# A change to a kernel

A Trainium2 kernel in Tile. Each change is traced through the code before it is run; then its result is given, and at the end why.

## The inputs

From the reference program:

~~~python
D_MODEL = 1024
BATCH = 1
SEQ = 1024
DEPTH = 2
CHUNK = 64
N_A = DEPTH // 2
N_B = DEPTH - N_A
GMLP_BLOCK = 128
GATE_DIM = 2 * D_MODEL
A_GROUPS = 8
A_GROUP_DIM = GATE_DIM // A_GROUPS
B_HEADS = 8
QK_NOPE = 128
QK_ROPE = 64
V_HEAD = 128
Q_LORA = 384
KV_LORA = 256
ROPE_THETA = 10000.0
Q_BLOCK = 128
D_FF = 4 * D_MODEL
EPS = 1e-6
kernel_name = "yoco_gmlp_mla_sqrelu_trunk"
_drawn_inputs = setup_inputs
def setup_inputs(seed: int = 0) -> dict:
    key = jax.random.key(seed)
    ks = jax.random.split(key, 24)
    def nrm(k, shape, fan_in, mult=1.0):
        return jax.random.normal(k, shape, jnp.float32) * (mult * fan_in ** -0.5)
    def gain(k, shape):
        return 1.0 + 0.05 * jax.random.normal(k, shape, jnp.float32)
    x = jax.random.normal(ks[0], (BATCH, SEQ, D_MODEL), jnp.float32)
    offset = jax.random.randint(ks[1], (BATCH, 1), 0, 4096, dtype=jnp.int32)
    positions = offset + jnp.arange(SEQ, dtype=jnp.int32)[None, :]
    return {
        "x": x,
        "positions": positions,
        "norm_mix_g": gain(ks[2], (DEPTH, D_MODEL)),
        "norm_mlp_g": gain(ks[3], (DEPTH, D_MODEL)),
        "a_w_in": nrm(ks[4], (N_A, D_MODEL, 2 * GATE_DIM), D_MODEL),
        "a_ln_v_g": gain(ks[5], (N_A, GATE_DIM)),
        "a_ln_v_b": 0.02 * jax.random.normal(ks[6], (N_A, GATE_DIM), jnp.float32),
        "a_w_s": nrm(ks[7], (N_A, A_GROUPS, GMLP_BLOCK, GMLP_BLOCK), GMLP_BLOCK, 0.5),
        "a_b_s": 1.0 + 0.1 * jax.random.normal(ks[8], (N_A, A_GROUPS, GMLP_BLOCK), jnp.float32),
        "a_w_out": nrm(ks[9], (N_A, GATE_DIM, D_MODEL), GATE_DIM),
        "b_w_q_a": nrm(ks[10], (N_B, D_MODEL, Q_LORA), D_MODEL),
        "b_q_norm_g": gain(ks[11], (N_B, Q_LORA)),
        "b_w_q_b": nrm(ks[12], (N_B, Q_LORA, B_HEADS * (QK_NOPE + QK_ROPE)), Q_LORA),
        "b_w_o": nrm(ks[13], (N_B, B_HEADS * V_HEAD, D_MODEL), B_HEADS * V_HEAD),
        "kv_src_norm_g": gain(ks[14], (D_MODEL,)),
        "kv_w_a": nrm(ks[15], (D_MODEL, KV_LORA + QK_ROPE), D_MODEL),
        "kv_a_norm_g": gain(ks[16], (KV_LORA,)),
        "kv_w_b": nrm(ks[17], (KV_LORA, B_HEADS * (QK_NOPE + V_HEAD)), KV_LORA),
        "mlp_w1": nrm(ks[18], (DEPTH, D_MODEL, D_FF), D_MODEL),
        "mlp_w2": nrm(ks[19], (DEPTH, D_FF, D_MODEL), D_FF, 0.5),
        "final_norm_g": gain(ks[20], (D_MODEL,)),
    }
def setup_inputs(seed=0):
    import zlib
    import numpy as np
    out = dict(_drawn_inputs(seed))
    spreads = {}
    factors = {'a_ln_v_g': 4.544,
     'a_ln_v_b': 8.0,
     'b_q_norm_g': 8.0,
     'kv_src_norm_g': 5.178,
     'kv_a_norm_g': 5.189}
    for name, (base, spread) in spreads.items():
        noise = np.random.default_rng([zlib.crc32(name.encode()), seed]).standard_normal(out[name].shape)
        drawn = base * np.exp(spread * noise) if base else spread * noise
        out[name] = __import__('jax').numpy.asarray(drawn.astype(out[name].dtype))
    for name, factor in factors.items():
        out[name] = (out[name] * factor).astype(out[name].dtype)
    return out
~~~

## The kernel

This version passes the check below.

~~~python
import math
from contextlib import ExitStack
import concourse.bass as bass
import concourse.tile as tile
from concourse import mybir
from concourse.masks import make_identity
from concourse._compat import with_exitstack
F32 = mybir.dt.float32
F32R = mybir.dt.float32r
I32 = mybir.dt.int32
BF16 = mybir.dt.bfloat16
AF = mybir.ActivationFunctionType
ALU = mybir.AluOpType
AX = mybir.AxisListType
PSUM = bass.MemoryType.PSUM
DRAM = bass.MemoryType.DRAM
P = 128
S = 1024
D = 1024
NT = S // P
NK = D // P
GATE = 2 * D
GROUPS = 8
BLK = 128
H = 8
DN = 128
DR = 64
DV = 128
QL = 384
KVL = 256
DFF = 4 * D
EPS = 1e-6
THETA = 10000.0
CHUNK = 64
NEG = -3.0e38
N_SLOT = 31
N_W = 6
N_WR = 4
N_ST = 4
N_T2 = 7
def _inv_2pi_pieces(n):
    import numpy as np
    from fractions import Fraction
    pi = Fraction(314159265358979323846264338327950288419716939937510, 10 ** 50)
    rest = 1 / (2 * pi)
    out = []
    for _ in range(n):
        e = math.floor(math.log2(abs(float(rest))))
        q = Fraction(2) ** (e - 11)
        v = round(rest / q) * q
        out.append(float(v))
        rest -= v
    return out
@with_exitstack
def trunk_kernel(ctx: ExitStack, tc: tile.TileContext, ins, out):
    nc = tc.nc
    cpool = ctx.enter_context(tc.tile_pool(name="cpool", bufs=1))
    act = ctx.enter_context(tc.tile_pool(name="act", bufs=N_SLOT))
    wp = ctx.enter_context(tc.tile_pool(name="wp", bufs=N_W))
    wrp = ctx.enter_context(tc.tile_pool(name="wrp", bufs=N_WR))
    stp = ctx.enter_context(tc.tile_pool(name="stp", bufs=N_ST))
    t2p = ctx.enter_context(tc.tile_pool(name="t2p", bufs=N_T2))
    dpool = ctx.enter_context(tc.tile_pool(name="dpool", bufs=1, space=DRAM))
    psp = ctx.enter_context(tc.tile_pool(name="psp", bufs=8, space=PSUM))
    uid = [0]
    def nm(s):
        uid[0] += 1
        return f"{s}{uid[0]}"
    def slot(shape, dt, name):
        return act.tile(shape, dt, tag="s", name=nm(name))
    def wslot(shape, dt, name):
        return wp.tile(shape, dt, tag="w", name=nm(name))
    def t2(shape, name, dt=F32):
        return t2p.tile(shape, dt, tag="t2", name=nm(name))
    def ps(name):
        return psp.tile([P, 512], F32, tag="ps", name=nm(name))
    def flat(ap):
        return ap.rearrange("p a b -> p (a b)")
    tmp = t2([P, 2, P], "tmp0")
    make_identity(nc, tmp[:, 0])
    identr = cpool.tile([P, P], F32R, name="identr")
    nc.vector.tensor_copy(identr, tmp[:, 0])
    nc.vector.memset(tmp[:, 1], 1.0)
    onesr = cpool.tile([P, P], F32R, name="onesr")
    nc.vector.tensor_copy(onesr, tmp[:, 1])
    ident = identr.bitcast(F32)
    ones = onesr.bitcast(F32)
    rows = [
        ("mix0", ins["norm_mix_g"][0], 8), ("mix1", ins["norm_mix_g"][1], 8),
        ("mlp0", ins["norm_mlp_g"][0], 8), ("mlp1", ins["norm_mlp_g"][1], 8),
        ("lng", ins["a_ln_v_g"][0], 16), ("lnb", ins["a_ln_v_b"][0], 16),
        ("final", ins["final_norm_g"], 8), ("src", ins["kv_src_norm_g"], 8),
        ("qn", ins["b_q_norm_g"][0], 3), ("kvn", ins["kv_a_norm_g"], 2),
    ]
    nrow = sum(n for _, _, n in rows)
    gT = cpool.tile([P, nrow], F32, name="gT")
    gcol = {}
    r0 = 0
    for name, ap, n in rows:
        gcol[name] = r0
        r0 += n
    def load_gains(part):
        grow = t2([nrow, P], "grow")
        n0 = n1 = gcol[part[0][0]]
        for name, ap, n in part:
            nc.scalar.dma_start(grow[n1 - n0:n1 - n0 + n, :], ap.rearrange("(r p) -> r p", p=P))
            n1 += n
        gps = ps("gps")
        nc.tensor.transpose(gps[:, :n1 - n0], grow[:n1 - n0], ident[:n1 - n0, :n1 - n0])
        nc.vector.tensor_copy(gT[:, n0:n1], gps[:, :n1 - n0])
    xin = ins["x"].rearrange("o (t p) d -> (o t) p d", p=P)
    xt = []
    for t in range(4, NT):
        xx = slot([P, D], F32, "x")
        nc.sync.dma_start(xx, xin[t])
        xt.append(xx)
    load_gains(rows[:1])
    def gain(name, k):
        c = gcol[name] + k
        return gT[:, c:c + 1]
    def rsqrt(dst, src, mult, n):
        xx = cpool.tile([P, 8], F32, tag="rs_x", bufs=2, name=nm("rsx"))[:, :n]
        ii = cpool.tile([P, 8], I32, tag="rs_i", bufs=2, name=nm("rsi"))[:, :n]
        aa = cpool.tile([P, 8], F32, tag="rs_a", bufs=2, name=nm("rsa"))[:, :n]
        yy = cpool.tile([P, 8], F32, tag="rs_y", bufs=2, name=nm("rsy"))[:, :n]
        nc.vector.tensor_scalar(xx, src, mult, EPS, op0=ALU.mult, op1=ALU.add)
        nc.vector.tensor_scalar(ii, xx.bitcast(I32), 1, None, op0=ALU.logical_shift_right)
        nc.vector.tensor_scalar(yy.bitcast(I32), ii, -1.0, float(0x5F3759DF), op0=ALU.mult, op1=ALU.add)
        for it in range(3):
            nc.vector.scalar_tensor_tensor(aa, yy, -0.5, xx, op0=ALU.mult, op1=ALU.mult)
            nc.vector.tensor_tensor(aa, aa, yy, op=ALU.mult)
            nc.vector.scalar_tensor_tensor(dst if it == 2 else yy, aa, 1.5, yy, op0=ALU.add, op1=ALU.mult)
    def tok_sums(ssq, j, name):
        p = ps(name)
        for t in range(4):
            nc.tensor.matmul(p[:, t:t + 1], lhsT=ssq[:, (4 * j + t) * P:(4 * j + t + 1) * P], rhs=ones[:, 0:1],
                             start=True, stop=True)
        return p[:, 0:4]
    def bcast_rows(dst, col, j):
        pp = ps("bcp")
        for t in range(4):
            dg = cpool.tile([P, P], F32, tag="dg", bufs=2, name=nm("dg"))
            nc.scalar.mul(dg, ident, col[:, 4 * j + t:4 * j + t + 1])
            nc.tensor.matmul(pp[:, t * P:(t + 1) * P], lhsT=ones, rhs=dg, start=True, stop=True)
        nc.scalar.copy(dst[:, j * 512:(j + 1) * 512], pp)
    def split(hi, lo, src, eng=nc.vector):
        nc.scalar.copy(hi, src)
        eng.tensor_tensor(lo, src, hi.bitcast(F32), op=ALU.subtract)
    def split_gain(hi, lo, src, g):
        nc.scalar.mul(hi, src, g)
        nc.vector.scalar_tensor_tensor(lo, src, g, hi.bitcast(F32), op0=ALU.mult, op1=ALU.subtract)
    PASSES = ((0, 0), (0, 1), (1, 0))
    def quarter(raw):
        q = []
        for r in raw:
            x = [slot([P, 2, 512], F32R, "xq") for _ in range(2)]
            split(flat(x[0]), flat(x[1]), flat(r))
            q += [[part[:, p] for part in x] for p in range(2)]
        return q
    def tsum(dst, a, b):
        for x, y, z in zip(dst, a, b):
            nc.vector.tensor_tensor(flat(x), flat(y), flat(z), op=ALU.subtract)
    def w_piece(src):
        w = wslot([P, 2, 4, P], F32R, "w")
        split(w[:, 0], w[:, 1], src)
        return w
    newest = [None]
    def prod(o, w, xq, first):
        for p in range(4):
            for ip, (wi, xi) in enumerate(PASSES):
                mm = nc.tensor.matmul(o, lhsT=w[:, wi, p, :], rhs=xq[p][xi],
                                      start=first and p == 0 and ip == 0, stop=p == 3 and ip == 2,
                                      skip_group_check=True)
        newest[0] = mm.ins
    def load_rows(src, k_par, csl, pool=None):
        shape = [P, 4, csl.stop - csl.start]
        r = slot(shape, F32, "wr") if pool == "s" else wrp.tile(shape, F32, tag="wr", name=nm("wr"))
        nc.sync.dma_start(r, src[k_par][:, :, csl])
        return r
    def by_parity(w):
        return w.rearrange("(p i q) c -> i q p c", i=2, q=P)
    class Resident:
        def __init__(self, raw, flip):
            self.raw, self.flip = raw, flip
            self.B, self.X = None, {}
        def __getitem__(self, n):
            f, raw = self.flip, self.raw
            if n not in self.X:
                if n in (1, 2, 3):
                    self.X[n] = quarter(raw[{1: (0, f), 2: (1, f), 3: (1, 1 - f)}[n]])
                    return self.X[n]
                if self.B is None:
                    self.B = {(a, b): raw[(a, b ^ f)] for a in range(2) for b in range(2)}
                B = self.B
                if n == 5:
                    T1 = [slot([P, 2, 512], F32, "T1") for _ in range(2)]
                    tsum(T1, B[0, 1], B[0, 0])
                    B[0, 0] = T1
                elif n == 6:
                    tsum(B[0, 0], B[1, 1], B[0, 0])
                elif n == 7:
                    tsum(B[0, 1], B[1, 1], B[0, 1])
                elif n == 4:
                    tsum(B[0, 0], B[1, 0], B[0, 0])
                self.X[n] = quarter(B[0, 1] if n == 7 else B[0, 0])
            return self.X[n]
    def pair_block(X, R, finish):
        lo, hi = slice(0, P), slice(P, 2 * P)
        a, c = ps("a"), ps("c")
        A11, A21, A12, A22 = R[0][:, :, lo], R[0][:, :, hi], R[1][:, :, lo], R[1][:, :, hi]
        w1 = w_piece(A11)
        S1 = stp.tile([P, 4, P], F32, tag="st", name=nm("S1"))
        nc.vector.tensor_tensor(S1, A21, A22, op=ALU.add)
        S2 = stp.tile([P, 4, P], F32, tag="st", name=nm("S2"))
        nc.vector.tensor_tensor(S2, S1, A11, op=ALU.subtract)
        nc.vector.tensor_tensor(A21, A11, A21, op=ALU.subtract)
        prod(a, w1, X[1], True)
        yield 1
        o11 = t2([P, 512], "o11")
        nc.scalar.copy(o11, a)
        prod(c, w_piece(S1), X[5], True)
        yield 5
        o22 = t2([P, 512], "o22")
        nc.scalar.copy(o22, c)
        w6 = w_piece(S2)
        nc.vector.tensor_tensor(S2, A12, S2, op=ALU.subtract)
        prod(a, w6, X[6], False)
        yield 6
        o12 = t2([P, 512], "o12")
        nc.scalar.copy(o12, a)
        prod(c, w_piece(S2), X[3], False)
        yield 3
        nc.vector.tensor_tensor(o12, c, o12, op=ALU.add)
        finish(0, 1, o12, False)
        prod(a, w_piece(A21), X[7], False)
        yield 7
        nc.vector.tensor_tensor(o22, a, o22, op=ALU.add)
        finish(1, 1, o22, False)
        b = ps("b")
        prod(b, w_piece(A12), X[2], True)
        yield 2
        nc.vector.tensor_tensor(o11, b, o11, op=ALU.add)
        finish(0, 0, o11, False)
        prod(a, w_piece(A22), X[4], False)
        yield 4
        finish(1, 0, a, True)
    def run(g):
        for _ in g:
            pass
    def scratch(n, name):
        return dpool.tile([n, 2, 2, 2, P, 2, 512], F32, name=name)
    h_d = [scratch(1, f"h_d{i}")[0] for i in range(4)]
    class Seven:
        def __init__(self, nch, flip, name):
            self.d = dpool.tile([nch, 7, 2, P, 2, 512], F32, name=name)
            self.flip = flip
            self.got = {}
        def store(self, n, f, t):
            nc.sync.dma_start(self.d[f // 4, n - 1, f % 4 // 2][:, f % 2], t)
        def put(self, f, i, j, t):
            b = j ^ self.flip
            B = self.got.setdefault(f, {})
            B[i, b] = t
            if (i, b) != (0, 1):
                self.store({(0, 0): 1, (1, 0): 2, (1, 1): 3}[i, b], f, t)
            def minus(n, x, y, into=None):
                t = t2([P, 512], f"T{n}") if into is None else into
                nc.vector.tensor_tensor(t, x, y, op=ALU.subtract)
                self.store(n, f, t)
                B[n] = t
            if 5 not in B and (0, 0) in B and (0, 1) in B:
                minus(5, B[0, 1], B[0, 0], B[0, 1] if 7 in B else None)
            if 7 not in B and (0, 1) in B and (1, 1) in B:
                minus(7, B[1, 1], B[0, 1], B[0, 1] if 5 in B else None)
            if 6 not in B and 5 in B and 7 in B:
                minus(6, B[1, 1], B[5], B[1, 1])
            if 4 not in B and 6 in B and (1, 0) in B:
                minus(4, B[1, 0], B[6])
            if 4 in B:
                del self.got[f]
    y_q = [Seven(4, 1, f"y_d{i}") for i in range(2)]
    g_q = Seven(2, 1, "g_d")
    o_q = Seven(1, 1, "o_d")
    NF = DR // 2
    cosT = cpool.tile([P, NT, NF], F32, name="cosT")
    sinT = cpool.tile([P, NT, NF], F32, name="sinT")
    def rope_tables():
        import numpy as np
        pos = t2([NT, 2, P], "pos")
        pos_i = pos[:, 0].bitcast(I32)
        nc.sync.dma_start(pos_i, ins["positions"].rearrange("o (t p) -> (o t) p", p=P))
        nc.vector.tensor_copy(pos[:, 1], pos_i)
        pps = ps("pps")
        nc.tensor.transpose(pps[:, :NT], pos[:, 1], ident[:NT, :NT])
        posT = cpool.tile([P, NT], F32, name="posT")
        nc.vector.tensor_copy(posT, pps[:, :NT])
        invf = (THETA ** (-np.arange(0, DR, 2) / float(DR))).astype(np.float32)
        fr = slot([P, 4, NT * NF], F32, "rope_f")
        i2 = slot([P, 4, NT * NF], F32R, "rope_i")
        it, rr = i2[:, 0:2].bitcast(I32), i2[:, 2]
        ang, lo, acc, f = (fr[:, i] for i in range(4))
        invt = cpool.tile([P, NF], F32, name="invt")
        for j in range(NF):
            nc.gpsimd.memset(invt[:, j:j + 1], float(invf[j]))
        yield
        for t in range(NT):
            nc.gpsimd.tensor_scalar(ang[:, t * NF:(t + 1) * NF], invt, posT[:, t:t + 1], None, op0=ALU.mult)
        yield
        nc.vector.tensor_copy(rr, ang)
        hi = rr.bitcast(F32)
        nc.vector.tensor_tensor(lo, ang, hi, op=ALU.subtract)
        pieces = _inv_2pi_pieces(5)
        first = True
        for a, ps_ in ((hi, pieces[:5]), (lo, pieces[:4])):
            for c in ps_:
                nc.vector.tensor_scalar(it[:, 0], a, c, None, op0=ALU.mult)
                nc.vector.scalar_tensor_tensor(acc if first else f, a, c, it[:, 0], op0=ALU.mult, op1=ALU.subtract)
                if not first:
                    nc.vector.tensor_tensor(acc, acc, f, op=ALU.add)
                first = False
                yield
        nc.vector.tensor_copy(it[:, 0], acc)
        nc.vector.tensor_tensor(acc, acc, it[:, 0], op=ALU.subtract)
        yield
        def wrap(u):
            nc.vector.scalar_tensor_tensor(u, u, 0.5, u, op0=ALU.is_gt, op1=ALU.subtract)
            nc.vector.scalar_tensor_tensor(u, u, 0.5, u, op0=ALU.is_gt, op1=ALU.subtract)
        wrap(acc)
        nc.vector.tensor_scalar(f, acc, 0.25, None, op0=ALU.add)
        wrap(f)
        yield
        nc.scalar.activation(flat(sinT), acc, AF.Sin, scale=2.0 * math.pi)
        nc.scalar.activation(flat(cosT), f, AF.Sin, scale=2.0 * math.pi)
    def rope(dst, src, t0, nt, nh, eng=nc.vector):
        c = cosT[:, t0:t0 + nt, :].unsqueeze(2).broadcast_to([P, nt, nh, NF])
        s = sinT[:, t0:t0 + nt, :].unsqueeze(2).broadcast_to([P, nt, nh, NF])
        x1, x2 = src[:, :, :, 0:NF], src[:, :, :, NF:DR]
        for (p1, p2, op, d) in ((x1, x2, ALU.subtract, dst[:, :, :, 0:NF]), (x2, x1, ALU.add, dst[:, :, :, NF:DR])):
            tt = t2([P, 2, nt, nh, NF], "rt")
            eng.tensor_tensor(tt[:, 0], p1, c, op=ALU.mult)
            eng.tensor_tensor(tt[:, 1], p2, s, op=ALU.mult)
            eng.tensor_tensor(d, tt[:, 0], tt[:, 1], op=op)
    ssx = cpool.tile([P, NT], F32, name="ssx")
    rx = cpool.tile([P, NT], F32, name="rx")
    rbc = cpool.tile([P, S], F32, tag="rbc", name="rbc_u")
    raw0 = {}
    def x_norm(j, xt):
        for t in range(4):
            junk = t2([P, D], "junk", BF16)
            nc.scalar.activation(junk, xt[t], AF.Square, accum_out=ssx[:, 4 * j + t:4 * j + t + 1])
        rsqrt(rx[:, 4 * j:4 * j + 4], ssx[:, 4 * j:4 * j + 4], 1.0 / D, 4)
        bcast_rows(rbc, rx, j)
    def x_half(j, xt):
        for i in range(2):
            raw0[i, j] = [slot([P, 2, 512], F32, "xr") for _ in range(2)]
            for pp in range(2):
                keep = slot([P, 2, 512], F32, "xk")
                for p2 in range(2):
                    k = 2 * (2 * pp + p2) + i
                    pt = ps("xtp")
                    for t in range(4):
                        nc.tensor.transpose(pt[:, t * P:(t + 1) * P], xt[t][:, k * P:(k + 1) * P], ident)
                    nc.vector.scalar_tensor_tensor(raw0[i, j][pp][:, p2], pt, gain("mix0", k),
                                                   rbc[:, j * 512:(j + 1) * 512], op0=ALU.mult, op1=ALU.mult)
                    nc.scalar.copy(keep[:, p2], pt)
                nc.sync.dma_start(h_d[0][i, j, pp], keep)
    w_in = by_parity(ins["a_w_in"][0])
    def v_rows(g2, m, a):
        c0 = GATE + g2 * 512 + m * 256
        return load_rows(w_in, a, slice(c0, c0 + 256))
    R_v = {(m, a): v_rows(0, m, a) for a, m in ((0, 0),)}
    xt2 = []
    for t in range(4):
        xx = slot([P, D], F32, "x")
        nc.sync.dma_start(xx, xin[t])
        xt2.append(xx)
    R_v.update({(m, a): v_rows(0, m, a) for a, m in ((1, 0), (0, 1), (1, 1))})
    x_norm(1, xt)
    x_half(1, xt)
    X0 = Resident(raw0, 1)
    X0[1], X0[2]
    x_norm(0, xt2)
    x_half(0, xt2)
    v_d = dpool.tile([GROUPS, 2, P, 4, 256], F32, name="v_d")
    stats = cpool.tile([P, NT, GROUPS, 6], F32, name="stats")
    for g2 in range(GROUPS // 2):
        R = R_v if g2 == 0 else {(m, a): v_rows(g2, m, a) for a, m in ((0, 0), (1, 0), (0, 1), (1, 1))}
        def tok_prod(o, src, xq, first):
            w = [wslot([P, 4, 256], F32R, "wv") for _ in range(2)]
            split(w[0], w[1], src)
            for t in range(4):
                oo = o[t // 2][:, (t % 2) * 256:(t % 2 + 1) * 256]
                for p in range(4):
                    for ip, (wi, xi) in enumerate(((0, 0), (1, 0), (0, 1))):
                        nc.tensor.matmul(oo, lhsT=xq[p][xi][:, t * P:(t + 1) * P], rhs=w[wi][:, p, :],
                                         start=first and t % 2 == 0 and p == 0 and ip == 0,
                                         stop=p == 3 and ip == 2, skip_group_check=True)
        def bank(ap):
            return ap.rearrange("p (a b) -> p a b", b=256)
        def v_out(V, m, j, psum=None):
            for q in range(2):
                dst = V[:, 2 * q:2 * q + 2]
                nc.scalar.activation(dst, dst if psum is None else bank(psum[q]), AF.Gelu)
                for t in (2 * q, 2 * q + 1):
                    nc.vector.bn_stats(stats[:, 4 * j + t, 2 * g2 + m, :], V[:, t, :])
            nc.sync.dma_start(v_d[2 * g2 + m, j], V)
        a = [ps("va") for _ in range(2)]
        tok_prod(a, R[0, 0], X0[1], True)
        V11 = slot([P, 4, 256], F32, "V")
        for q in range(2):
            nc.scalar.copy(V11[:, 2 * q:2 * q + 2], bank(a[q]))
        b = [ps("vb") for _ in range(2)]
        tok_prod(b, R[0, 1], X0[2], True)
        for q in range(2):
            nc.vector.tensor_tensor(V11[:, 2 * q:2 * q + 2], bank(b[q]), V11[:, 2 * q:2 * q + 2], op=ALU.add)
        v_out(V11, 0, 1)
        S1 = wslot([P, 4, 256], F32, "vS1")
        nc.vector.tensor_tensor(S1, R[1, 0], R[1, 1], op=ALU.add)
        c = [ps("vc") for _ in range(2)]
        tok_prod(c, S1, X0[5], True)
        V22 = slot([P, 4, 256], F32, "V")
        for q in range(2):
            nc.scalar.copy(V22[:, 2 * q:2 * q + 2], bank(c[q]))
        nc.vector.tensor_tensor(S1, S1, R[0, 0], op=ALU.subtract)
        tok_prod(a, S1, X0[6], False)
        V12 = slot([P, 4, 256], F32, "V")
        for q in range(2):
            nc.scalar.copy(V12[:, 2 * q:2 * q + 2], bank(a[q]))
        nc.vector.tensor_tensor(R[0, 0], R[0, 0], R[1, 0], op=ALU.subtract)
        tok_prod(a, R[0, 0], X0[7], False)
        for q in range(2):
            nc.vector.tensor_tensor(V22[:, 2 * q:2 * q + 2], bank(a[q]), V22[:, 2 * q:2 * q + 2], op=ALU.add)
        v_out(V22, 1, 0)
        tok_prod(a, R[1, 1], X0[4], False)
        v_out(slot([P, 4, 256], F32, "V"), 1, 1, a)
        nc.vector.tensor_tensor(S1, R[0, 1], S1, op=ALU.subtract)
        tok_prod(c, S1, X0[3], False)
        for q in range(2):
            nc.vector.tensor_tensor(V12[:, 2 * q:2 * q + 2], bank(c[q]), V12[:, 2 * q:2 * q + 2], op=ALU.add)
        v_out(V12, 0, 0)
        if g2 == 0:
            load_gains(rows[1:])
    mv = cpool.tile([P, NT, 2], F32, name="mv")
    for t in range(NT):
        nc.vector.bn_aggr(mv[:, t, :], stats[:, t].rearrange("p g s -> p (g s)"))
    rstd = cpool.tile([P, NT], F32, name="rstd")
    rsqrt(rstd, mv[:, :, 1], 1.0, NT)
    nbias = cpool.tile([P, NT], F32, name="nbias")
    nc.vector.scalar_tensor_tensor(nbias, mv[:, :, 0], -1.0, rstd, op0=ALU.mult, op1=ALU.mult)
    def spatial(g):
        wsb = cpool.tile([P, 2, P], F32, tag="wsb", bufs=2, name=nm("wsb"))
        nc.sync.dma_start(wsb[:, 0], ins["a_w_s"][0, g])
        nc.sync.dma_start(wsb[:, 1], ins["a_b_s"][0, g:g + 1].broadcast_to([P, BLK]))
        nc.vector.memset(wsb[0:CHUNK, 0, CHUNK:BLK], 0.0)
        wps = ps("wsp")
        nc.tensor.transpose(wps[:, 0:P], wsb[:, 0], ident)
        wsT = cpool.tile([P, 2, P], F32R, tag="wsT", bufs=2, name=nm("wsT"))
        split(wsT[:, 0], wsT[:, 1], wps[:, 0:P])
        for part in range(2):
            nc.tensor.matmul(wps[:, P:2 * P], lhsT=onesr, rhs=wsT[:, part], start=part == 0, stop=part == 1)
        B2 = cpool.tile([P, 2, P], F32, tag="B2", bufs=2, name=nm("B2"))
        for m in range(2):
            nc.vector.scalar_tensor_tensor(B2[:, m, :], wps[:, P:2 * P], gain("lnb", 2 * g + m), wsb[:, 1],
                                           op0=ALU.mult, op1=ALU.add)
        return wsT, B2
    spat = [spatial(0)]
    for g in range(GROUPS):
        R = [load_rows(w_in, a, slice(g * 256, (g + 1) * 256)) for a in range(2)]
        wsT, B2 = spat.pop(0)
        if g + 1 < GROUPS:
            spat.append(spatial(g + 1))
        V = {}
        for j in range(2):
            v = slot([P, 4, 256], F32, "V")
            nc.sync.dma_start(v, v_d[g, j])
            for t in range(4):
                nc.scalar.activation(v[:, t, :], v[:, t, :], AF.Identity, bias=nbias[:, 4 * j + t:4 * j + t + 1],
                                     scale=rstd[:, 4 * j + t:4 * j + t + 1])
            V[j] = [v]
        def gate(m, b, u, in_psum):
            j = b ^ 1
            src, u = u, t2([P, 512], "u") if in_psum else u
            nc.scalar.activation(u, src, AF.Gelu)
            if len(V[j]) == 1:
                V[j] += [wslot([P, 4, 256], F32R, "vh") for _ in range(2)]
                split(V[j][1], V[j][2], V[j][0])
            vh = V[j][1:]
            sv = t2([P, 4, P], "sv")
            for q in range(2):
                pv = ps("svp")
                for t in range(2):
                    for vi in range(2):
                        nc.tensor.matmul(pv[:, t * 256:(t + 1) * 256], lhsT=vh[vi][:, 2 * q + t, m * P:(m + 1) * P], rhs=flat(wsT),
                                         start=vi == 0, stop=vi == 1)
                pv = pv.rearrange("p (t w b) -> p t w b", t=2, w=2)
                sq = sv[:, 2 * q:2 * q + 2]
                nc.vector.scalar_tensor_tensor(sq, pv[:, :, 1], gain("lng", 2 * g + m),
                                               B2[:, m, :].unsqueeze(1).broadcast_to([P, 2, P]),
                                               op0=ALU.mult, op1=ALU.add)
                nc.vector.scalar_tensor_tensor(sq, pv[:, :, 0], gain("lng", 2 * g + m), sq, op0=ALU.mult, op1=ALU.add)
            nc.vector.tensor_tensor(u, u, flat(sv), op=ALU.mult)
            g_q.put(g, m, j, u)
        run(pair_block(X0, R, gate))
    GIVES = {1: ((0, 0),), 2: ((0, 0),), 5: ((1, 1), (0, 1)), 6: ((0, 1),), 7: ((1, 1),), 4: ((1, 0),), 3: ((0, 1),)}
    def down(acc, y, wsrc, hprev, hnext, after, order=(1, 2, 5, 3, 6, 7, 4), rpool=("s", None), last=None,
             halves=False):
        waiting = []
        nch, flip = y.d.shape[0], y.flip
        chained = order.index(3) == order.index(5) + 1
        gives = dict(GIVES)
        if chained:
            gives[5] = ((1, 1),)
        ends = {c: max((order.index(n), n) for n in gives if c in gives[n])[1] for c in ((0, 0), (0, 1), (1, 0), (1, 1))}
        def load_acc(i, b):
            j = b ^ flip
            acc[i, j] = [slot([P, 2, 512], F32, "acc") for _ in range(2)]
            for pp in range(2):
                nc.sync.dma_start(acc[i, j][pp], hprev[i, j, pp])
        def flush():
            while waiting:
                after(*waiting.pop(0))
        lo, hi = slice(0, P), slice(P, 2 * P)
        for ch in range(nch):
            wk = by_parity(wsrc[ch * 1024:(ch + 1) * 1024])
            R = {}
            def loadQ(n):
                q = []
                for pp in range(2):
                    r = slot([P, 2, 512], F32, "yr")
                    nc.sync.dma_start(r, y.d[ch, n - 1, pp])
                    q.append(r)
                return q
            def loadR(m, a):
                R[m, a] = load_rows(wk, a, slice(m * 256, (m + 1) * 256), rpool[a])
            Q = {order[0]: loadQ(order[0])}
            for m in range(4):
                loadR(m, 0)
                if ch == 0 and m == 1:
                    load_acc(0, 0)
            Q[order[1]] = loadQ(order[1])
            for m in range(4):
                loadR(m, 1)
            if ch == 0:
                yield
            a = [ps("da") for _ in range(4)]
            S, c = {}, {}
            def put(i, b, m, src, final):
                j = b ^ flip
                x = acc[i, j][m // 2][:, m % 2]
                flush()
                if final and ch == nch - 1:
                    hn = t2([P, 512], "hn")
                    nc.vector.tensor_tensor(hn, src, x, op=ALU.add)
                    if hnext is not None:
                        nc.scalar.dma_start(hnext[i, j, m // 2][:, m % 2], hn)
                    waiting.append((i, j, m, hn, x))
                else:
                    nc.vector.tensor_tensor(x, src, x, op=ALU.add)
            def piece(n, m):
                A11, A21, A12, A22 = R[m, 0][:, :, lo], R[m, 0][:, :, hi], R[m, 1][:, :, lo], R[m, 1][:, :, hi]
                if n == 5:
                    S[m] = stp.tile([P, 4, P], F32, tag="st", name=nm("S"))
                    nc.vector.tensor_tensor(S[m], A21, A22, op=ALU.add)
                    w = w_piece(S[m])
                    nc.vector.tensor_tensor(S[m], S[m], A11, op=ALU.subtract)
                    return w
                if n == 3:
                    nc.vector.tensor_tensor(A21, A11, A21, op=ALU.subtract)
                    nc.vector.tensor_tensor(A11, A12, S[m], op=ALU.subtract)
                return w_piece({1: A11, 2: A12, 3: A11, 4: A22, 6: S.get(m), 7: A21}[n])
            for at, n in enumerate(order):
                xq = quarter(Q.pop(n))
                if at + 2 < len(order):
                    Q[order[at + 2]] = loadQ(order[at + 2])
                if halves and ch == nch - 1 and at == len(order) - 1:
                    ws = [piece(n, m) for m in range(4)]
                    for half in range(2):
                        sl = slice(half * 256, (half + 1) * 256)
                        for m in range(4):
                            for p in range(4):
                                for ip, (wi, xi) in enumerate(PASSES):
                                    nc.tensor.matmul(a[m][:, sl], lhsT=ws[m][:, wi, p, :], rhs=xq[p][xi][:, sl],
                                                     start=False, stop=p == 3 and ip == 2, skip_group_check=True)
                            flush()
                            x = acc[1, flip][m // 2][:, m % 2, sl]
                            hn = t2([P, 256], "hn")
                            nc.vector.tensor_tensor(hn, a[m][:, sl], x, op=ALU.add)
                            waiting.append((1, flip, m, hn, x, half))
                    break
                for m in range(4):
                    w = piece(n, m)
                    if n in (1, 6, 7, 4):
                        o = a[m]
                    elif n == 3 and chained:
                        o = c[m]
                    else:
                        o = c[m] = ps("dc")
                    prod(o, w, xq, n in (1, 2, 5) or (n == 3 and not chained))
                    for i, b in gives[n]:
                        put(i, b, m, o, ends[i, b] == n)
                    if last is not None and ch == nch - 1 and at == len(order) - 1 and m == 1:
                        last()
                yield
                if ch == 0 and at == 0:
                    load_acc(1, 1)
                    load_acc(0, 1)
                    load_acc(1, 0)
        flush()
    def squares(ssq, i, j, p, hn):
        sl = slice(j * 512, (j + 1) * 512)
        if (i, p) == (0, 0):
            nc.scalar.activation(ssq[:, sl], hn, AF.Square)
        else:
            sq = t2([P, 512], "sq")
            nc.scalar.activation(sq, hn, AF.Square)
            nc.gpsimd.tensor_tensor(ssq[:, sl], ssq[:, sl], sq, op=ALU.add)
    def collector(gname):
        ssq = cpool.tile([P, S], F32, tag="ssq", name=nm("ssq"))
        order = {}
        def after(i, j, p, hn, x):
            if gname is None:
                nc.scalar.copy(x, hn)
            else:
                nc.scalar.mul(x, hn, gain(gname, 2 * p + i))
            first = order.setdefault(j, (i, p))
            squares(ssq, *((0, j, 0) if first == (i, p) else (1, j, 1)), hn)
        return ssq, after
    class Factors:
        def __init__(self, ssq):
            self.ssq = ssq
            self.r = cpool.tile([P, NT], F32, tag="r", bufs=1, name=nm("r"))
            self.rb = cpool.tile([P, S], F32, tag="rbc", name=nm("rbc"))
        def sums(self, q):
            rsqrt(self.r[:, 4 * q:4 * q + 4], tok_sums(self.ssq, q, "tsum"), 1.0 / D, 4)
        def bcast(self, q):
            bcast_rows(self.rb, self.r, q)
    ssq1, after1 = collector("mlp0")
    fac1 = Factors(ssq1)
    raw1 = {}
    run(down(raw1, g_q, ins["a_w_out"][0], h_d[0], h_d[1], after1))
    def mlp(l, raw, fac, hprev, hnext, after, acc, between=iter(()), last=None, halves=False):
        w1 = by_parity(ins["mlp_w1"][l])
        X = Resident(raw, 1)
        rb = fac.rb
        def block(f):
            R = [load_rows(w1, a, slice(f * 256, (f + 1) * 256)) for a in range(2)]
            def relu2(m, b, z, in_psum):
                if f > 1:
                    next(between, None)
                j = b ^ 1
                rj = rb[:, j * 512:(j + 1) * 512]
                y = t2([P, 512], "y") if in_psum else z
                nc.vector.scalar_tensor_tensor(y, z, 0.0, rj, op0=ALU.max, op1=ALU.mult)
                nc.scalar.activation(y, y, AF.Square)
                y_q[l].put(f, m, j, y)
            return pair_block(X, R, relu2)
        pair = block(0), block(1)
        for _ in range(7):
            n = [next(g) for g in pair][0]
            with tc.issue_after(newest[0]):
                if n in (1, 6):
                    fac.sums(n // 6)
                if n in (3, 2):
                    fac.bcast(3 - n)
        for g in pair:
            run(g)
        for f in range(2, DFF // 256):
            run(block(f))
        run(down(acc, y_q[l], ins["mlp_w2"][l], hprev, hnext, after, last=last, halves=halves))
    rh = cpool.tile([P, NT], F32, name="rh")
    X2, raw2 = {}, {}
    class Latent:
        def __init__(self, wsrc, gname, cols, nlat, gn, tag, place):
            self.cols, self.nlat, self.gn, self.tag = cols, nlat, gn, tag
            self.wt = []
            for k in range(NK):
                r = t2([P, cols], tag + "wr")
                nc.sync.dma_start(r, wsrc[k * P:(k + 1) * P, :])
                w = {"wr": lambda: wrp.tile([P, 2, cols], F32R, tag="wr", name=nm("wl")),
                     "w": lambda: wslot([P, 2, cols], F32R, "wl"),
                     "s": lambda: slot([P, 2, cols], F32R, "wl")}[place[k]]()
                split_gain(w[:, 0], w[:, 1], r, gain(gname, k))
                self.wt.append(w)
            self.ss = cpool.tile([P, NT], F32, name=tag + "ss")
            self.rl = cpool.tile([P, NT], F32, name=tag + "rl")
            self.raw = {}
            self.T = [[None, None] for _ in range(nlat // P)]
        def rows(self, j, then=None):
            cols, nlat = self.cols, self.nlat
            for tt in range(4):
                t = 4 * j + tt
                if tt % 2 == 0:
                    self.raw[t // 2] = slot([P, 2, cols], F32, self.tag + "raw")
                o = ps("lps")[:, :cols]
                for k in range(NK):
                    for ip, (wi, xi) in enumerate(((0, 0), (1, 0), (0, 1))):
                        nc.tensor.matmul(o, lhsT=X2[k % 2, j][k // 2][xi][:, tt * P:(tt + 1) * P],
                                         rhs=self.wt[k][:, wi, :],
                                         start=k == 0 and ip == 0, stop=k == NK - 1 and ip == 2)
                if tt == 0 and then is not None:
                    then()
                rr = self.raw[t // 2][:, t % 2, :]
                nc.scalar.mul(rr, o, rh[:, t:t + 1])
                junk = t2([P, QL], "junk")
                nc.scalar.activation(junk[:, :nlat], rr[:, :nlat], AF.Square, accum_out=self.ss[:, t:t + 1])
        def normalise(self, j):
            nlat = self.nlat
            rsqrt(self.rl[:, 4 * j:4 * j + 4], self.ss[:, 4 * j:4 * j + 4], 1.0 / nlat, 4)
            for t in range(4 * j, 4 * j + 4):
                rr = self.raw[t // 2][:, t % 2, :nlat]
                nc.vector.tensor_scalar(rr, rr, self.rl[:, t:t + 1], None, op0=ALU.mult)
        def turn(self, j):
            for k in range(self.nlat // P):
                pt = ps("ltp")
                for t in range(4):
                    tb = 4 * j + t
                    nc.tensor.transpose(pt[:, t * P:(t + 1) * P], self.raw[tb // 2][:, tb % 2, k * P:(k + 1) * P], ident)
                self.T[k][j] = x = slot([P, 2, 512], F32R, self.tag + "T")
                split_gain(x[:, 0], x[:, 1], pt, gain(self.gn, k))
    kpe = []
    def rope_key(raw, j):
        kr = t2([P, 4, 1, DR], "kr")
        for q in range(2):
            rope(kr[:, 2 * q:2 * q + 2], raw[2 * j + q][:, :, KVL:KVL + DR].unsqueeze(2), 4 * j + 2 * q, 2, 1)
        kh = t2([P, 4, 2, DR], "kh", F32R)
        kl = t2([P, 4, 2, DR], "kl", F32R)
        for d in range(2):
            nc.vector.tensor_copy(kh[:, :, d, :], kr[:, :, 0, :])
            nc.vector.tensor_tensor(kl[:, :, d, :], kr[:, :, 0, :], kh[:, :, d, :].bitcast(F32), op=ALU.subtract)
        return kh, kl
    def rope_key_T(kx):
        kp = slot([P, 2, 512], F32R, "kpe")
        for part in range(2):
            pt = ps("kpt")
            for i in range(4):
                nc.tensor.transpose(pt[:, i * P:(i + 1) * P].bitcast(F32R), flat(kx[part][:, i]), identr)
            nc.vector.tensor_copy(kp[:, part], pt)
        kpe.append(kp)
    wqb = ins["b_w_q_b"][0].rearrange("(k p) (h c) -> p k h c", p=P, c=DN + DR)
    wkvb = ins["kv_w_b"].rearrange("(k p) (h c) -> p k h c", p=P, c=DN + DV)
    class RopeQueries:
        def __init__(self, hh, eng):
            self.eng = eng
            wa, wb = wslot([P, 2, 2, 4 * DR], F32R, "wqp"), wslot([P, 2, 2, 4 * DR], F32R, "wqp")
            self.w = [wa[:, 0], wa[:, 1], wb[:, 0]]
            for k in range(3):
                r = t2([P, 4, DR], "wqr")
                nc.sync.dma_start(r, wqb[:, k, 4 * hh:4 * hh + 4, DN:DN + DR])
                split(self.w[k][:, 0], self.w[k][:, 1], flat(r))
            self.out = [slot([P, S], F32R, "qpe") for _ in range(4)]
        def rotate(self, j):
            self.qq = []
            for q in range(2):
                o = ps("qpps")
                for t2_ in range(2):
                    t = 2 * q + t2_
                    for k in range(3):
                        for ip, (wi, xi) in enumerate(((0, 0), (1, 0), (0, 1))):
                            nc.tensor.matmul(o[:, t2_ * 256:(t2_ + 1) * 256], lhsT=cqT[k][j][:, xi, t * P:(t + 1) * P],
                                             rhs=self.w[k][:, wi, :], start=k == 0 and ip == 0, stop=k == 2 and ip == 2)
                qs = t2([P, 2, 4, DR], "qs")
                nc.scalar.copy(qs, o.rearrange("p (a b c) -> p a b c", a=2, b=4))
                rot = t2([P, 2, 4, DR], "rot")
                rope(rot, qs, 4 * j + 2 * q, 2, 4, self.eng[q])
                qx = slot([P, 2, 4, 2, DR], F32R, "qx")
                for t2_ in range(2):
                    split(qx[:, t2_, :, 0, :], qx[:, t2_, :, 1, :], rot[:, t2_], nc.gpsimd)
                self.qq.append(qx)
        def turn(self, j):
            for h in range(4):
                pt = ps("qpt")
                for t in range(4):
                    nc.tensor.transpose(pt[:, t * P:(t + 1) * P].bitcast(F32R), flat(self.qq[t // 2][:, t % 2, h]), identr)
                nc.vector.tensor_copy(self.out[h][:, j * 512:(j + 1) * 512], pt)
    def small_w(src, shape, name):
        r = t2(shape, name + "r")
        nc.sync.dma_start(r, src)
        w = stp.tile([shape[0], 2] + shape[1:], F32R, tag="st", name=nm(name))
        split(w[:, 0], w[:, 1], r)
        return [w[:, 0], w[:, 1]]
    def project(w, T, name):
        res = []
        for j in range(2):
            o = ps(name + "p")
            for k in range(len(T)):
                for ip, (wi, xi) in enumerate(PASSES):
                    nc.tensor.matmul(o, lhsT=w[wi][:, k, :], rhs=T[k][j][:, xi, :],
                                     start=k == 0 and ip == 0, stop=k == len(T) - 1 and ip == 2)
            x = slot([P, 2, 512], F32R, name)
            split(x[:, 0], x[:, 1], o)
            res.append(x)
        return res
    def values_w(hp):
        return [small_w(wkvb[:, k, 2 * hp:2 * hp + 2, DN:DN + DV], [P, 2, DV], "wv") for k in range(2)]
    def values(wv):
        vt = []
        for tp in range(NT // 2):
            o = ps("vvps")
            for i in range(2):
                t = 2 * tp + i
                for k in range(2):
                    for ip, (wi, xi) in enumerate(((0, 0), (1, 0), (0, 1))):
                        nc.tensor.matmul(o[:, i * 256:(i + 1) * 256],
                                         lhsT=ckvT[k][t // 4][:, xi, (t % 4) * P:(t % 4 + 1) * P], rhs=flat(wv[k][wi]),
                                         start=k == 0 and ip == 0, stop=k == 1 and ip == 2)
            v = slot([P, 2, 2, 2 * DV], F32R, "vt")
            split(v[:, 0], v[:, 1], o.rearrange("p (a b) -> p a b", b=256))
            vt.append(v)
        return vt
    def keys_w(h):
        return small_w(wkvb[:, :, h, 0:DN], [P, 2, DN], "wk")
    def queries_w(h):
        r = t2([P, 3, DN], "wqr")
        nc.sync.dma_start(r, wqb[:, :, h, 0:DN])
        if h == 0:
            w = wslot([P, 2, 3, DN], F32R, "wq")
            w = [w[:, 0], w[:, 1]]
        else:
            w = [stp.tile([P, 3, DN], F32R, tag="st", name=nm("wq")) for _ in range(2)]
        split(w[0], w[1], r)
        return w
    scale = float(DN + DR) ** -0.5
    def scores(h, jp, prob, half):
        kt, qt, qh = kts[h], qts[h], qpe[h]
        for i in (2 * jp + half,):
            nk = (i + 1) * P
            chunks = [(c, min(512, nk - c * 512)) for c in range((nk + 511) // 512)]
            sc = [ps("sc") for _ in chunks]
            ti = slice((i % 4) * P, (i % 4 + 1) * P)
            qp = qh[:, i * P:(i + 1) * P]
            ql = qt[i // 4]
            ops = [(ql[:, 0, ti], kt, 0), (ql[:, 0, ti], kt, 1), (ql[:, 1, ti], kt, 0), (qp, kpe, 0), (qp, kpe, 1)]
            for c, n in chunks:
                for io, (lh, kk, part) in enumerate(ops):
                    nc.tensor.matmul(sc[c][:, 0:n], lhsT=lh, rhs=kk[c][:, part, 0:n],
                                     start=io == 0, stop=io == len(ops) - 1)
            c, n = chunks[-1]
            nc.vector.memset(sc[c][0:CHUNK, n - CHUNK:n], NEG)
            mx = cpool.tile([P, 8], F32, tag="mx", bufs=6, name=nm("mx"))
            for c, n in chunks:
                nc.vector.tensor_reduce(mx[:, c:c + 1], sc[c][:, 0:n], axis=AX.X, op=ALU.max)
            if len(chunks) > 1:
                nc.vector.tensor_tensor(mx[:, 0:1], mx[:, 0:1], mx[:, 1:2], op=ALU.max)
            nc.vector.tensor_scalar(mx[:, 2:3], mx[:, 0:1], -scale, None, op0=ALU.mult)
            pr = wrp.tile([P, S], F32, tag="wr", name=nm("prob"))
            for c, n in chunks:
                nc.scalar.activation(pr[:, c * 512:c * 512 + n], sc[c][:, 0:n], AF.Exp, bias=mx[:, 2:3], scale=scale,
                                     accum_out=mx[:, 3 + c:4 + c])
            if len(chunks) > 1:
                nc.vector.tensor_tensor(mx[:, 3:4], mx[:, 3:4], mx[:, 4:5], op=ALU.add)
            nc.vector.reciprocal(mx[:, 5:6], mx[:, 3:4])
            nc.vector.tensor_scalar(pr[:, :nk], pr[:, :nk], mx[:, 5:6], None, op0=ALU.mult)
            prob.append(pr)
    ofs = {}
    def turn(jp, prob):
        PT = []
        for g in range(jp + 1):
            pt = ps("ptp")
            blocks = [(0, 0), (0, 1), (1, 0), (1, 1)] if g < jp else [(0, 0), (0, 1), (1, 1)]
            for n, (b, ii) in enumerate(blocks):
                kb = 2 * g + b
                nc.tensor.transpose(pt[:, n * P:(n + 1) * P], prob[ii][:, kb * P:(kb + 1) * P], ident)
            n = len(blocks) * P
            x = wslot([P, 2, 512], F32R, "PT")
            split(x[:, 0, :n], x[:, 1, :n], pt[:, :n])
            PT.append(x)
        return PT
    def mix(h, jp, PT):
        vt = vts[h // 2]
        nkb = 2 * jp + 2
        vsl = slice((h % 2) * DV, (h % 2 + 1) * DV)
        po = ps("po")
        for kb in range(nkb):
            q0 = P if kb == nkb - 1 else 0
            c0 = 256 * (kb % 2)
            for ip, (vi, pi) in enumerate(PASSES):
                nc.tensor.matmul(po[:, q0:256], lhsT=vt[kb // 2][:, vi, kb % 2, vsl],
                                 rhs=PT[kb // 2][:, pi, c0:c0 + 256 - q0],
                                 start=(kb == 0 and ip == 0), stop=(kb == nkb - 1 and ip == 2))
        if (h, jp // 2) not in ofs:
            ofs[h, jp // 2] = [t2([P, 512], "of"), 0]
        of = ofs[h, jp // 2]
        nc.scalar.copy(of[0][:, (jp % 2) * 256:(jp % 2 + 1) * 256], po[:, :256])
        of[1] += 1
        if of[1] == 2:
            o_q.put(h // 2, h % 2, jp // 2, of[0])
    kts, qts, vts, qpe = {}, {}, {}, []
    ssq2, after2 = collector(None)
    L = {}
    def first_half():
        for i in range(2):
            X2[i, 0] = quarter(raw2[i, 0])
        L["kv"] = Latent(ins["kv_w_a"], "src", KVL + DR, KVL, "kvn", "kv", ["s"] * 8)
    mlp(0, raw1, fac1, h_d[1], h_d[2], after2, raw2, rope_tables(), first_half)
    def factors(j):
        rsqrt(rh[:, 4 * j:4 * j + 4], tok_sums(ssq2, j, "sums2"), 1.0 / D, 4)
    kv = L["kv"]
    lq = Latent(ins["b_w_q_a"][0], "mix1", QL, QL, "qn", "q", ["w"] * 4 + ["wr"] * 4)
    kv.rows(0, lambda: factors(0))
    for i in range(2):
        X2[i, 1] = quarter(raw2[i, 1])
    lq.rows(0)
    kx = rope_key(kv.raw, 0)
    kv.normalise(0)
    kv.rows(1, lambda: factors(1))
    rope_key_T(kx)
    kv.turn(0)
    lq.normalise(0)
    kx = rope_key(kv.raw, 1)
    kv.normalise(1)
    ckvT, cqT = kv.T, lq.T
    wv, wk, wk1 = values_w(0), keys_w(0), keys_w(1)
    lq.rows(1)
    rope_key_T(kx)
    kv.turn(1)
    lq.turn(0)
    lq.normalise(1)
    vts[0] = values(wv)
    kts[0] = project(wk, ckvT, "kt")
    rq = RopeQueries(0, (nc.vector, nc.vector))
    wq = queries_w(0)
    lq.turn(1)
    qpe += rq.out
    rq.rotate(0)
    kts[1] = project(wk1, ckvT, "kt")
    qts[0] = project(wq, cqT, "qt")
    rq.turn(0)
    steps = [(h, jp) for h in range(H) for jp in range(NT // 2)]
    prob = {st: [] for st in steps}
    scores(*steps[0], prob[steps[0]], 0)
    scores(*steps[0], prob[steps[0]], 1)
    rq.rotate(1)
    raw3 = {}
    w = {}
    ssq3, after3 = collector("mlp1")
    fac3 = Factors(ssq3)
    w_o = down(raw3, o_q, ins["b_w_o"][0], h_d[2], h_d[3], after3, (1, 5, 3, 6, 7, 2, 4), ("s", "s"))
    for n, (h, jp) in enumerate(steps):
        at = n % 4
        nxt = steps[n + 1] if n + 1 < len(steps) else None
        if n == 28:
            next(w_o)
        if nxt is None:
            next(w_o)
        if at == 3:
            PT = turn(jp, prob.pop((h, jp)))
        if nxt:
            scores(*nxt, prob[nxt], 0)
        if at < 3:
            PT = turn(jp, prob.pop((h, jp)))
        if nxt:
            scores(*nxt, prob[nxt], 1)
        mix(h, jp, PT)
        if n == 0:
            rq.turn(1)
        if h + 1 < H:
            if at == 0:
                if h > 0:
                    kts[h + 1] = project(w["k"], ckvT, "kt")
                w["q"] = queries_w(h + 1)
                if h % 2 == 1:
                    w["v"] = values_w(h // 2 + 1)
            elif at == 1:
                if h % 2 == 1:
                    vts[h // 2 + 1] = values(w["v"])
            elif at == 2:
                qts[h + 1] = project(w["q"], cqT, "qt")
            elif h + 2 < H:
                w["k"] = keys_w(h + 2)
        if h == 1 and at == 3:
            rq = RopeQueries(1, (nc.gpsimd, nc.gpsimd))
            qpe += rq.out
            rq.rotate(0)
        elif h == 2 and at == 1:
            rq.turn(0)
        elif h == 2 and at == 3:
            rq.rotate(1)
        elif h == 3 and at == 0:
            rq.turn(1)
    run(w_o)
    ot = {}
    ssq4 = cpool.tile([P, S], F32, tag="ssq", name="ssq4")
    rf4 = cpool.tile([P, NT], F32, name="rf4")
    count = [0, 0]
    def final_out(j, t0, nt, sums):
        rj = rf4[:, 4 * j + t0:4 * j + t0 + nt]
        rsqrt(rj, sums, 1.0 / D, nt)
        od = out[0].rearrange("(j t q) d -> j q t d", j=2, q=P)
        for p in range(4):
            for t in range(nt):
                o = ot[p, j][:, t0 + t, :]
                if t % 2 == 0:
                    nc.vector.tensor_scalar(o, o, rj[:, t:t + 1], None, op0=ALU.mult)
                else:
                    nc.scalar.mul(o, o, rj[:, t:t + 1])
            nc.sync.dma_start(od[j][:, t0:t0 + nt, p * 256:(p + 1) * 256], ot[p, j][:, t0:t0 + nt])
    def after4(i, j, p, hn, x, half=None):
        nc.scalar.mul(x, hn, gain("final", 2 * p + i))
        t0, nt = (0, 4) if half is None else (2 * half, 2)
        if half is None:
            squares(ssq4, *((0, j, 0) if count[j] == 0 else (1, j, 1)), hn)
        else:
            sq = t2([P, 256], "sq")
            nc.scalar.activation(sq, hn, AF.Square)
            s4 = ssq4[:, j * 512 + half * 256:j * 512 + (half + 1) * 256]
            (nc.vector if p == 3 else nc.gpsimd).tensor_tensor(s4, s4, sq, op=ALU.add)
        pt = ps("fin")
        for t in range(nt):
            nc.tensor.transpose(pt[:, t * P:(t + 1) * P], x[:, t * P:(t + 1) * P], ident)
        if (p, j) not in ot:
            ot[p, j] = slot([P, 4, 256], F32, "ot")
        nc.vector.tensor_copy(ot[p, j][:, t0:t0 + nt, i * P:(i + 1) * P],
                              pt[:, :nt * P].rearrange("p (a b) -> p a b", b=P))
        count[j] += 1
        if half is None and count[j] == NK:
            final_out(j, 0, 4, tok_sums(ssq4, j, "sums4"))
        elif half is not None and p == 3:
            sums = ps("sums4")
            for t in range(2):
                tb = 4 * j + t0 + t
                nc.tensor.matmul(sums[:, t:t + 1], lhsT=ssq4[:, tb * P:(tb + 1) * P], rhs=ones[:, 0:1],
                                 start=True, stop=True)
            final_out(j, t0, nt, sums[:, 0:2])
    mlp(1, raw3, fac3, h_d[3], None, after4, {}, halves=True)
_INS = ["x", "positions", "norm_mix_g", "norm_mlp_g", "a_w_in", "a_ln_v_g", "a_ln_v_b", "a_w_s",
        "a_b_s", "a_w_out", "b_w_q_a", "b_q_norm_g", "b_w_q_b", "b_w_o", "kv_src_norm_g", "kv_w_a",
        "kv_a_norm_g", "kv_w_b", "mlp_w1", "mlp_w2", "final_norm_g"]
def kernel(**inputs):
    import numpy as np
    import concourse.bacc as bacc
    from concourse.bass_utils import run_bass_kernel_spmd
    nc = bacc.Bacc("TRN2", target_bir_lowering=False, num_devices=1)
    arrays, aps = {}, {}
    for name in _INS:
        a = np.ascontiguousarray(inputs[name])
        arrays[f"in_{name}_dram"] = a
        aps[name] = nc.dram_tensor(f"in_{name}_dram", a.shape, mybir.dt.from_np(a.dtype), kind="ExternalInput").ap()
    out = nc.dram_tensor("out_0_dram", (1, S, D), F32, kind="ExternalOutput").ap()
    with tile.TileContext(nc, schedule_with_timeline_sim=True) as tc:
        trunk_kernel(tc, aps, out)
    r = run_bass_kernel_spmd(nc, [arrays], core_ids=[0])
    return r.results[0]["out_0_dram"]
~~~

## The check

Each version is built for the chip and then run in the instruction-level simulator with its race detector on. The run must end, and the outputs must be finite and agree with the reference within bounds. A version can fail by a data race, a semaphore race, a deadlock, NaN or inf, wrong values, a read of memory that it has not written, or a refusal by the build. The simulator fills memory that was never written with NaN and refuses most reads of bytes that still belong to an earlier tile. Tile gives a tile its slot at its first write; tiles of one tag take their slots in the order in which the code first writes them, while other ready work may be reordered; a deadlock over slots is found when the kernel is built.

## Change 1, to the kernel above

~~~diff
--- before.py
+++ after.py
@@ -34,8 +34,8 @@
 CHUNK = 64
 NEG = -3.0e38
 N_SLOT = 31
-N_W = 6
-N_WR = 4
+N_W = 7
+N_WR = 3
 N_ST = 4
 N_T2 = 7
 def _inv_2pi_pieces(n):
~~~

### Trace

1. The diff, in order.
   - `N_W = 6` becomes 7: pool `wp`, tag "w", gains one slot.
   - `N_WR = 4` becomes 3: pool `wrp`, tag "wr", loses one slot.
   - No shape, index, PSUM bank or written semaphore changes.

2. Space. The largest "w" tiles are `[P, 2, 4, P]`, `[P, 4, 256]`, `[P, 2, 512]` and `[P, 2, 2, 4 * DR]`, each 1024 four-byte elements, so 4096 bytes per partition. The largest "wr" tiles are `[P, 4, 256]` and `[P, S]`, also 4096 bytes. One slot added and one removed leaves the SBUF total at the same value, 10 slots over the two pools. Space closes here.

3. The "w" tag with 7 slots. More slots only loosen the waits for that tag. The first trip of the value loop takes two `wv` tiles per `tok_prod`, plus `vS1`; nothing there tightens.

4. The "wr" tag, first users. `v_rows` calls `load_rows(w_in, a, slice(c0, c0 + 256))` with `pool=None`, so each call makes `wrp.tile(shape, F32, tag="wr", ...)` and its DMA is the first write. The order is `R_v = {(m, a): ... for a, m in ((0, 0),)}`, giving R[0,0], and then `for a, m in ((1, 0), (0, 1), (1, 1))`, giving R[0,1], R[1,0] and R[1,1] as keys (m, a). That is four tiles on three slots: R[0,0] takes slot 0, R[0,1] slot 1, R[1,0] slot 2, and R[1,1] must wait for a release.

5. Can any of the first three be released before R[1,1] is loaded? A tile is released after all its traced accessors, so the last accessor of each decides.
   - R[1,0]: it is read by `nc.vector.tensor_tensor(S1, R[1, 0], R[1, 1], op=ALU.add)`, which reads R[1,1] itself. That instruction cannot run before R[1,1] has been written.
   - R[0,0]: after `tok_prod(a, R[0, 0], X0[1], True)` it is still read by `nc.vector.tensor_tensor(S1, S1, R[0, 0], op=ALU.subtract)`, which needs S1 from the add above. It is then rewritten by `R[0, 0] - R[1, 0]` and read again by `tok_prod(a, R[0, 0], X0[7], False)`.
   - R[0,1]: after `tok_prod(a/b ...)` with `X0[2]` it is read by `nc.vector.tensor_tensor(S1, R[0, 1], S1, op=ALU.subtract)`, near the end of the trip, which also needs S1.
   All three releases depend on the load of R[1,1], and that load depends on one of those releases. The cycle is closed.

6. Correction to step 5: the product of R[0,1] is `tok_prod(b, R[0, 1], X0[2], True)`, into `b`; the dependence is unchanged.

7. Could reordering break the cycle? The links are data dependences on S1 and slot dependences on one tag, whose tiles are first written in code order. No later "wr" tile can go ahead, and no ready instruction frees a slot. With four slots all four tiles fit, which is why the unchanged constant works.

8. Remaining "wr" users, briefly. In `down` with `rpool=("s", None)`, the tiles R[m,1] for m = 0..3 make four "wr" tiles. R[0,1] is last read at n=4 through A22, while R[3,1] is needed at n=2, and the pieces of both go into tiles of tag "w", which are first written in code order, so a cycle returns. `lq` places `["wr"] * 4`, four `wl` tiles; every row product in `rows(0)` sums over all k, and the tiles are read again in `rows(1)`, so a fourth one has no slot either. In `mlp`, `pair = block(0), block(1)` holds two "wr" tiles per block in lockstep, again four.

9. Attention probabilities: for `at < 3`, two current tiles plus `scores(*nxt, prob[nxt], 0)` make three, and `turn` then frees two before the next. For `at == 3`, `turn` comes first. Three slots suffice there, so that use adds no fault.

10. Weighing. The cycle in step 5 lies at the first value group, is independent of schedule, and is met when slots are allotted during the build, before any data moves. Steps 8's cycles lie later. Nothing points to a race, a wrong value or an uninitialised read that could come first. The forecast is a slot deadlock found by the build on R[1,1] of `R_v`.

Verdict before the run: it deadlocks (chance of passing: 2 in 100).

### Result

The version deadlocked.

~~~text
DeadlockException: Deadlock detected!
Tile wr15_129 (needed by I-130, InstDMACopy from kernel.py::178) is waiting for a slot of tag 'wr' of pool 'wrp' (bufs=3); all of that tag's slots are held by wr13_125, wr14_127, wr8_115.
Tile wsb270_2413 (needed by I-2414, InstDMACopy from kernel.py::452) is waiting for a slot of tag 'wsb' of pool 'cpool' (bufs=2); all of that tag's slots are held by wsb222_2152, wsb228_2170.
If the tiles on a line above must be live at the same time, raise bufs= for their tag or give some of them another tag.
  line 1039, in kernel: with tile.TileContext(nc, schedule_with_timeline_sim=True) as tc:
~~~

## Trying a fix

Step 5 found this fault. wr15_129, the load at I-130, is R[1,1]; wr8_115, wr13_125 and wr14_127 are R[0,0], R[0,1] and R[1,0], holding all three slots. `N_WR = 3` is the fault and returns to 4; `N_W = 7` stays. The `wsb` line only follows. Pool `cpool` must supply 4096 bytes.

~~~diff
--- before.py
+++ after.py
@@ -36,5 +36,5 @@
 N_SLOT = 31
 N_W = 7
-N_WR = 3
+N_WR = 4
 N_ST = 4
 N_T2 = 7
@@ -283,6 +283,6 @@
     o_q = Seven(1, 1, "o_d")
     NF = DR // 2
-    cosT = cpool.tile([P, NT, NF], F32, name="cosT")
-    sinT = cpool.tile([P, NT, NF], F32, name="sinT")
+    cosT = cpool.tile([P, NT, NF], F32, tag="B2", bufs=2, name="cosT")
+    sinT = cpool.tile([P, NT, NF], F32, tag="B2", bufs=2, name="sinT")
     def rope_tables():
         import numpy as np
@@ -383,5 +383,5 @@
     x_half(0, xt2)
     v_d = dpool.tile([GROUPS, 2, P, 4, 256], F32, name="v_d")
-    stats = cpool.tile([P, NT, GROUPS, 6], F32, name="stats")
+    stats = cpool.tile([P, NT, GROUPS, 6], F32, tag="ssq", name="stats")
     for g2 in range(GROUPS // 2):
         R = R_v if g2 == 0 else {(m, a): v_rows(g2, m, a) for a, m in ((0, 0), (1, 0), (0, 1), (1, 1))}
@@ -449,5 +449,5 @@
     nc.vector.scalar_tensor_tensor(nbias, mv[:, :, 0], -1.0, rstd, op0=ALU.mult, op1=ALU.mult)
     def spatial(g):
-        wsb = cpool.tile([P, 2, P], F32, tag="wsb", bufs=2, name=nm("wsb"))
+        wsb = cpool.tile([P, 2, P], F32, tag="wsb", bufs=1, name=nm("wsb"))
         nc.sync.dma_start(wsb[:, 0], ins["a_w_s"][0, g])
         nc.sync.dma_start(wsb[:, 1], ins["a_b_s"][0, g:g + 1].broadcast_to([P, BLK]))
~~~

Four "wr" slots hold all four tiles, also in `down`, `lq` and the paired blocks. The extra 4096 bytes are met by 2048 from `cosT` and `sinT`, 1536 from `stats` and 1024 from `wsb`, 4608 in all. `stats` is dead before `ssq1`, and the last `B2` before the sine writes; one `wsb` serves serial calls. The risk is a slot cycle through these shared tags, but each earlier tile is released without the later one. Chance of passing: 91 in 100.

The patched version passed the check.

The run confirms that four "wr" slots end the deadlock and the whole patch fits; it was not run on a chip. It cures the fault for the check, giving up the change's smaller "wr" pool and, with one `wsb`, some overlap between `spatial` calls. No hunk was tested alone. "must supply 4096 bytes" is too strong: a bound that keeps the old total, not a proven shortage. `down` and `lq` are mended by the same constant.

## Why change 1 failed

The rule is Tile's: a slot returns only after every access to its tile, so a tag needs as many slots as it has tiles that must be live together. The first value group needs four, and `N_WR = 4` gave its lines that number before the change. The waiting `wsb` load is likely a consequence of the stalled value stage; the message does not tie the two.

On a chip. The build stops while the instructions are being ordered, so no program exists and nothing reaches a chip.

The trace in hindsight. Steps 4 and 5 decided it, and the message names the holders and the waiter they give.

Recounted: 1024 elements of four bytes are 4096 bytes, and 7 + 3 is ten slots; the patched version has 7 + 4, eleven. Four `wl` tiles and the four R[m,1] tiles in `down` each exceed three slots. Those later places were not run with three, because the build stopped at the first. For `mlp`, the cycle that step 8 leaves untraced closes too: `w_piece(S1)` of `block(1)` needs the fourth "wr" tile, and the later pieces of `block(0)`, which still read its two tiles, come after it in tag "w". The patched version's four slots hold four tiles in each place. The result settles step 7's doubt: reordering did not open the cycle.

To carry over. When a pool's `bufs` is lowered, find for each use of the tag the tiles that hold all its slots while another tile waits, and check whether the last access of every holder depends on the waiting tile, for example through data or through the order and slots of another tag. If one holder can be released without it, that wait is no deadlock.
